# A change to a kernel

A Trainium2 kernel in Tile. Each change is traced through the code before it is run; then its result is given, and at the end why.

## The inputs

From the reference program:

~~~python
D_MODEL = 1024
BATCH = 1
SEQ = 512
DEPTH = 1
HEAD_DIM = 64
A_HEADS = 8
A_KV_HEADS = 2
B_HEADS = 8
B_KV_HEADS = 2
WINDOW = 128
BLOCK = 128
GRID_W = 64
ROPE_THETA = 10000.0
N_EXPERTS = 32
TOP_K = 4
D_FF = 1024
MOE_BLOCK = 128
SWIGLU_LIMIT = 7.0
SWIGLU_ALPHA = 1.702
LN_EPS = 1e-5
RMS_EPS = 1e-6
NEG_INF = -1e30
DN_ALPHA = (2.0 * DEPTH) ** 0.25
DN_BETA = (8.0 * DEPTH) ** -0.25
A_Q = A_HEADS * HEAD_DIM
A_KV = A_KV_HEADS * HEAD_DIM
B_Q = B_HEADS * HEAD_DIM
B_KV = B_KV_HEADS * HEAD_DIM
IN_SPLITS = (A_Q, A_KV, A_KV, B_Q, B_KV, B_KV, D_MODEL, D_MODEL)
IN_WIDTH = sum(IN_SPLITS)
IN_OFFSETS = tuple(int(o) for o in np.cumsum(IN_SPLITS)[:-1])
ALIBI_SLOPES = tuple(2.0 ** (-8.0 * (h + 1) / A_HEADS) for h in range(A_HEADS))
kernel_name = "hybrid_window_grid_attn_moe_deepnorm"
_drawn_inputs = setup_inputs
def setup_inputs(seed: int = 0) -> dict:
    key = jax.random.key(seed)
    ks = jax.random.split(key, 24)
    def nrm(k, shape, scale):
        return jax.random.normal(k, shape, jnp.float32) * scale
    col_scale = jnp.concatenate([
        jnp.ones((A_Q + A_KV,), jnp.float32), jnp.full((A_KV,), DN_BETA, jnp.float32),
        jnp.ones((B_Q + B_KV,), jnp.float32), jnp.full((B_KV,), DN_BETA, jnp.float32),
        jnp.ones((2 * D_MODEL,), jnp.float32)])
    return {
        "x": nrm(ks[0], (BATCH, SEQ, D_MODEL), 1.0),
        "ln0_g": 1.0 + nrm(ks[1], (D_MODEL,), 0.02),
        "ln0_b": nrm(ks[2], (D_MODEL,), 0.02),
        "w_in": nrm(ks[3], (DEPTH, D_MODEL, IN_WIDTH), D_MODEL ** -0.5) * col_scale,
        "a_sink": nrm(ks[4], (DEPTH, A_HEADS), 0.5),
        "b_q_norm": 1.0 + nrm(ks[5], (DEPTH, HEAD_DIM), 0.02),
        "b_k_norm": 1.0 + nrm(ks[6], (DEPTH, HEAD_DIM), 0.02),
        "w_branch_a": nrm(ks[7], (DEPTH, A_Q, D_MODEL), A_Q ** -0.5),
        "w_branch_b": nrm(ks[8], (DEPTH, B_Q, D_MODEL), B_Q ** -0.5),
        "w_out": nrm(ks[9], (DEPTH, D_MODEL, D_MODEL), D_MODEL ** -0.5 * DN_BETA),
        "ln1_g": 1.0 + nrm(ks[10], (DEPTH, D_MODEL), 0.02),
        "ln1_b": nrm(ks[11], (DEPTH, D_MODEL), 0.02),
        "w_router": nrm(ks[12], (DEPTH, D_MODEL, N_EXPERTS), D_MODEL ** -0.5),
        "b_router": nrm(ks[13], (DEPTH, N_EXPERTS), 0.01),
        "w_gate": nrm(ks[14], (DEPTH, N_EXPERTS, D_MODEL, D_FF), D_MODEL ** -0.5),
        "b_gate": nrm(ks[15], (DEPTH, N_EXPERTS, D_FF), 0.01),
        "w_up": nrm(ks[16], (DEPTH, N_EXPERTS, D_MODEL, D_FF), D_MODEL ** -0.5 * DN_BETA),
        "b_up": nrm(ks[17], (DEPTH, N_EXPERTS, D_FF), 0.01),
        "w_down": nrm(ks[18], (DEPTH, N_EXPERTS, D_FF, D_MODEL), D_FF ** -0.5 * DN_BETA),
        "b_down": nrm(ks[19], (DEPTH, N_EXPERTS, D_MODEL), 0.01),
        "ln2_g": 1.0 + nrm(ks[20], (DEPTH, D_MODEL), 0.02),
        "ln2_b": nrm(ks[21], (DEPTH, D_MODEL), 0.02),
    }
def setup_inputs(seed=0):
    import zlib
    import numpy as np
    out = dict(_drawn_inputs(seed))
    spreads = {}
    factors = {'a_sink': 26.327,
     'b_q_norm': 8.0,
     'b_k_norm': 8.0,
     'w_branch_b': 2.699,
     'b_router': 4.655,
     'b_gate': 27.399,
     'b_up': 33.217,
     'b_down': 8.0,
     'ln2_g': 8.728,
     'ln2_b': 8.124}
    for name, (base, spread) in spreads.items():
        noise = np.random.default_rng([zlib.crc32(name.encode()), seed]).standard_normal(out[name].shape)
        drawn = base * np.exp(spread * noise) if base else spread * noise
        out[name] = jnp.asarray(drawn.astype(out[name].dtype))
    for name, factor in factors.items():
        out[name] = (out[name] * factor).astype(out[name].dtype)
    return out
~~~

## The kernel

This version passes the check below. Parts that the changes do not touch are left out, as marked.

~~~python
import math
from contextlib import ExitStack
from itertools import chain
import concourse.bass as bass
import concourse.tile as tile
from concourse import mybir
from concourse._compat import with_exitstack
from concourse.bass import ds
F32 = mybir.dt.float32
F32R = mybir.dt.float32r
BF16 = mybir.dt.bfloat16
I32 = mybir.dt.int32
U32 = mybir.dt.uint32
AF = mybir.ActivationFunctionType
OP = mybir.AluOpType
AX = mybir.AxisListType
PSUM = bass.MemoryType.PSUM
DRAM = bass.MemoryType.DRAM
DM = 1024
T = 512
NT = T // 128
# ... lines 22 to 24 left out
NE = 32
# ... lines 26 to 34 left out
C_ID, C_IE, C_KB, C_RK, C_CAP, C_P, C_PM, C_IH, C_PH, C_KC, C_END = 0, 128, 160, 192, 224, 256, 257, 259, 260, 261, 262
SMALL = {e: e in (1, 27, 30, 31) or 2 <= e <= 24 and e % 2 == 0 for e in range(NE)} | {"o": False}
CAP = [64 if SMALL[e] else 128 for e in range(NE)]
class Stream:
# ... lines 39 to 46 left out
    def add(self, shape, load, halves):
# ... lines 48 to 62 left out
    def pump(self, at):
        self.load()
        while self.split < len(self.halves) and self.split <= min(at + self.look, self.limit):
# ... lines 66 to 76 left out
            self.low.tensor_tensor(l, src, h.bitcast(F32), op=OP.subtract)
# ... lines 78 to 94 left out
def hybrid_attention_moe(ctx: ExitStack, tc: tile.TileContext, x, ln0_g, ln0_b, w_in, a_sink, b_q_norm, b_k_norm,
# ... lines 96 to 116 left out
    ps = pool("ps", space=PSUM)
# ... lines 118 to 124 left out
    def split_to(h, l, src):
        nc.scalar.activation(h, src, AF.Copy)
        nc.vector.tensor_tensor(l, src, h.bitcast(F32), op=OP.subtract)
# ... lines 128 to 133 left out
    con = keep.tile([128, C_END], F32, name="con")
    ident = con[:, C_ID:C_ID + 128]
# ... lines 136 to 138 left out
    nc.sync.dma_start(con, consts)
# ... lines 140 to 143 left out
    nc.sync.dma_start(sink[:, 0], a_sink.to_broadcast([128, NH]))
    wi = w_in.rearrange("(k p) c -> p k c", p=128)
    def in_chunk(c0, mode):
# ... lines 147 to 152 left out
        return list(st.add((8, 256), load, halves))
# ... lines 154 to 160 left out
    for c in range(4):
# ... lines 162 to 165 left out
        h_br += st.add((8, 256), load, [(lambda r, i=i: r[:, 4 * i:4 * i + 4], hl((4, 256))) for i in range(2)])
    h_wo = []
    for c in range(4):
        v = w_out.rearrange("(k p) c -> p k c", p=128)[:, 2 * c:2 * c + 2]
        h_wo += st.add((2, DM), lambda raw, v=v: nc.sync.dma_start(raw, v),
# ... lines 171 to 179 left out
    def expert_chunks(w, e, ahead=False, behind=None):
        r = []
        for c in range(4):
            def load(raw, c=c):
                v = w[0, ds(expert_at(e), 1)]
                if SMALL[e]:
# ... lines 186 to 192 left out
            halves = [(lambda q, i=i: q[:, i:i + 1], None if SMALL[e] else hl((1, DM))) for i in range(2)]
            if behind is not None:
                r += st.use(behind + c, halves)
            else:
                r += st.add((2, DM), load, [] if ahead else halves)
        return r
    def load_gb(raw):
        for i, v in enumerate((ln2_g, ln2_b)):
            nc.sync.dma_start(raw[:, i], v.to_broadcast([128, DM]))
# ... lines 202 to 206 left out
    for e in range(NE + 1):
# ... lines 208 to 216 left out
        if e == NE - 1:
            before_y = len(st.chunks)
            h_g2 = st.add((2, DM), load_gb, [(lambda q: q, None)])[0]
            h_rank = {(r, q): st.add((2, DM), load_rank(r, q), [(lambda v: v, None)])[0]
                      for q in range(2) for r in range(4)}
    st.load()
    def rstd_of(r, var, s, eps):
# ... lines 224 to 227 left out
        nc.vector.tensor_scalar(v, var, s, eps, op0=OP.mult, op1=OP.add)
        nc.vector.reciprocal(r, v)
# ... lines 230 to 232 left out
        nc.vector.scalar_tensor_tensor(r, q, 1.5, r, op0=OP.add, op1=OP.mult)
# ... lines 234 to 250 left out
    def table(f):
        r = keep.tile([128, 1], F32, name="table", bufs=2)
        nc.scalar.activation(r, con[:, :1], f)
# ... lines 254 to 261 left out
    for i in range(2):
        for t, (r, nmr) in enumerate(stats):
            z = two(acc[:, t])[i]
            if t % 2:
                nc.vector.tensor_scalar(z, z, r, nmr, op0=OP.mult, op1=OP.add)
            else:
                nc.scalar.activation(z, z, AF.Identity, bias=nmr, scale=r)
    p = ps.tile([128, 32], F32, name="pp", bufs=2)
# ... lines 270 to 272 left out
    def h_turn(k):
        p = ps.tile([128, T], F32, name="s", bufs=3)
# ... lines 275 to 278 left out
        if k % 3 == 0:
            nc.vector.tensor_scalar(f, p, g, b, op0=OP.mult, op1=OP.add)
# ... lines 281 to 283 left out
        return lambda: nc.vector.tensor_tensor(hTL[:, k], f, hTH[:, k].bitcast(F32), op=OP.subtract)
    def proj_t(half, done):
        wh, wl = st.get(half)
        p = ps.tile([128, T], F32, name="pp", bufs=2)
# ... lines 288 to 293 left out
    def proj_k(halves, done, tag, bufs):
        p = [ps.tile([128, 2, 256], F32, name=tag, bufs=bufs) for _ in range(2)]
# ... lines 296 to 310 left out
    def key_stack(p, kk):
# ... lines 312 to 315 left out
        for g in range(2):
            a, b = halves64(g)
            nc.vector.tensor_tensor(kk[a, 2 + g], p[a], kk[a, g].bitcast(F32), op=OP.subtract)
            nc.vector.tensor_tensor(kk[b, 2 + g], p[a], kk[a, g].bitcast(F32), op=OP.subtract)
    def q_stack(p, q, h):
# ... lines 321 to 323 left out
        for g in range(2):
            a, b = halves64(g)
            nc.vector.tensor_tensor(q[b, h + g], p[a], q[a, h + g].bitcast(F32), op=OP.subtract)
    def att_scores(q, kk, pair, qb, banded, scale=None):
# ... lines 328 to 331 left out
        for i in range(2):
            h = 2 * pair + i
            s = ps.tile([128, T], F32, name="s", bufs=3)[:, :w]
# ... lines 335 to 338 left out
            if banded:
                c = (k0 - qb + 1) * 128
                nc.vector.tensor_tensor_reduce(e, s, bias[h][:, c:c + w], 1.0, sink[:, 1, h:h + 1], op0=OP.add,
                                               op1=OP.max, accum_out=mx[:, i:i + 1])
            else:
                nc.vector.reduce_max(mx[:, i:i + 1], s, AX.X)
# ... lines 345 to 352 left out
        if banded:
            es = hd.tile([128, 2], F32, name="es", bufs=3)
            nc.vector.tensor_tensor(es, sink[:, 0, 2 * pair:2 * pair + 2], nm, op=OP.add)
        sm = hd.tile([128, 2], F32, name="sm", bufs=3)
        for i in range(2):
            sc = SCALE if scale is None else scale[:, qb, 2 * pair + i:2 * pair + i + 1]
            nc.scalar.activation(P[i], S[i], AF.Exp, bias=nm[:, i:i + 1], scale=sc, accum_out=sm[:, i:i + 1])
        if banded:
            nc.scalar.activation(es, es, AF.Exp)
        return P, sm, es, k0, k1, g
    def att_divide(P, sm, es, *more):
        if es is not None:
            nc.vector.tensor_tensor(sm, sm, es, op=OP.add)
        nc.vector.reciprocal(sm, sm)
# ... lines 367 to 369 left out
    def att_turn(banded, P, k0, k1, g):
        PT = []
        for i, e in enumerate(P):
            p = ps.tile([128, NT, 128], F32, name="pt", bufs=2)
# ... lines 374 to 387 left out
    def attention(q, kk, v, oT, banded, prep=None, scale=None):
        units = [(qb, pair) for qb in range(NT) for pair in range(4)]
        S, U, po = {}, {}, None
        for n in range(len(units) + 2):
# ... lines 392 to 399 left out
            if n >= 2:
                ob, pair = units[n - 2]
                if pair == 0:
                    po = ps.tile([128, 4, 128], F32, name="o")
# ... lines 404 to 419 left out
    def v_turn(vt):
        p2 = ps.tile([128, NT, 128], F32, name="s", bufs=3)
# ... lines 422 to 424 left out
    pv = [ps.tile([128, T], F32, name="pt", bufs=2) for _ in range(2)]
# ... lines 426 to 451 left out
    table(AF.Exp)
# ... lines 453 to 459 left out
    for i in range(4):
        nc.gpsimd.dma_start(Y[i * T:(i + 1) * T].rearrange("(p r) d -> p (r d)", p=128),
                            zero[:, None].to_broadcast([128, 8, T]))
# ... lines 463 to 476 left out
    nc.gpsimd.dma_start(qkn[:, 0], b_q_norm.to_broadcast([128, HD]))
    nc.gpsimd.dma_start(qkn[:, 1], b_k_norm.to_broadcast([128, HD]))
# ... lines 479 to 481 left out
    for i in range(2):
        nc.vector.tensor_tensor(tab[i][:, :, 0], ropes[:, :, 0], qkn[:, i:i + 1].to_broadcast([128, NT, HD]), op=OP.mult)
# ... lines 484 to 492 left out
    def mean_square(dst, src):
# ... lines 494 to 496 left out
        nc.vector.reduce_sum(dst, d, AX.X)
    def rotate(eng, src, scale, i, t):
# ... lines 499 to 501 left out
        if scale is not None:
            eng.tensor_tensor(src, src, scale[:, :, None].to_broadcast(bc), op=OP.mult)
        for a in range(2):
            o, s_ = (v.rearrange("p n (h a d) -> p n h a d", a=2, d=16) for v in (u, src))
            w = tab[i][:, t, 1].rearrange("p (h a d) -> p h a d", a=2, d=16)[:, None, :, a]
            eng.tensor_tensor(o[:, :, :, a], s_[:, :, :, 1 - a], w.to_broadcast([128, n, 2, 16]), op=OP.mult)
        eng.tensor_tensor(src, src, tab[i][:, t, 0][:, None].to_broadcast(bc), op=OP.mult)
        eng.tensor_tensor(src, src, u, op=OP.add)
    sq = {}
    def q_done(c):
        def done(t, p):
# ... lines 513 to 517 left out
            if c:
                nc.vector.reduce_sum(rs[:, t, 0:8], sq[t].rearrange("p (n d) -> p n d", d=HD), AX.X)
        return done
    parts = {}
    def k_parts(t):
        d = parts["k", t] = hd.tile([128, 2, 2, 2, HD], F32R, name="kp", bufs=2)
        src = rk[:, t][:, :, None].to_broadcast([128, 2, 2, HD])
        nc.scalar.activation(d[:, :, 0], src, AF.Copy)
        nc.vector.tensor_tensor(d[:, :, 1], src, d[:, :, 0].bitcast(F32), op=OP.subtract)
    def k_turn(t):
        d = parts.pop(("k", t))
        p = ps.tile([128, 4, 128], F32R, name="pt", bufs=2)
# ... lines 530 to 533 left out
    def q_parts(t):
        parts[t] = []
        for i in range(2):
# ... lines 537 to 539 left out
            nc.vector.tensor_tensor(d[:, :, 1], r, d[:, :, 0].bitcast(F32), op=OP.subtract)
            parts[t].append(d)
    def q_turn(t):
        for i, d in enumerate(parts.pop(t)):
            p = ps.tile([128, 4, 128], F32R, name="pt", bufs=2)
# ... lines 545 to 576 left out
    table(AF.Exp)
# ... lines 578 to 606 left out
    for cc in range(4):
        for i, g in enumerate((gA, gB)):
            wh, wl = st.get(h_br[2 * cc + i])
            for c in (2 * cc, 2 * cc + 1):
                nc.scalar.activation(g[c], g[c], AF.Sigmoid)
                p = ps.tile([128, T], F32, name="s", bufs=3)
# ... lines 613 to 616 left out
        for c in (2 * cc, 2 * cc + 1):
            m = hd.tile([128, T], F32, name="f", bufs=2)
            nc.vector.tensor_tensor(m, gA[c], gB[c], op=OP.add)
            h, l = hd.tile([128, T], F32R, name=f"ga{c}"), hd.tile([128, T], F32R, name=f"gb{c}")
            nc.scalar.activation(h, m, AF.Copy, scale=1.0 / ALPHA)
            nc.vector.scalar_tensor_tensor(l, m, 1.0 / ALPHA, h.bitcast(F32), op0=OP.mult, op1=OP.subtract)
            M.append((h, l))
    for n, v in (("g1", ln1_g), ("b1", ln1_b)):
        for i in range(2):
            gv[n, i] = hd.tile([128, T], F32, name="P", bufs=4)
            nc.gpsimd.dma_start(gv[n, i], v[:, i * 512:i * 512 + 512].to_broadcast([128, 512]))
    wr = hd.tile([128, 2, KT, NE], F32, name="tab")
    nc.gpsimd.dma_start(wr[:, 0], w_router[0].rearrange("(k p) e -> p k e", p=128))
    nc.vector.tensor_tensor(wr[:, 1], wr[:, 0], cols[:, 2][:, :, None].to_broadcast([128, KT, NE]), op=OP.mult)
    cb = hd.tile([128, NE], F32, name="cb")
    nc.gpsimd.dma_start(cb, b_router.to_broadcast([128, NE]))
    p = ps.tile([128, NE], F32, name="o")
    for k in range(KT):
        nc.tensor.matmul(p, cols[:, 3, k:k + 1].to_broadcast([128, 128]), wr[:, 0, k], start=k == 0, stop=k == KT - 1)
    nc.vector.tensor_tensor(cb, p, cb, op=OP.add)
    iota_e = con[:, C_IE:C_IE + NE]
# ... lines 638 to 656 left out
    def z_turn(t):
        zt[t] = []
        for i in range(2):
            p = ps.tile([128, 4, 128], F32, name="pp", bufs=2)
# ... lines 661 to 664 left out
    def route(t):
        p = ps.tile([128, NE], F32, name="pp", bufs=2)
        for k in range(KT):
            nc.tensor.matmul(p, zt[t][k // 4][:, k % 4], wr[:, 1, k], start=k == 0, stop=k == KT - 1)
        nc.vector.tensor_tensor(lg[:, t], p, cb, op=OP.add)
        nc.vector.max(m8[:, t], lg[:, t])
        nc.vector.memset(m8[:, t, 4:], 3e38)
        nc.vector.match_replace(hot[:, t], m8[:, t], lg[:, t], -3e38)
        nc.vector.tensor_tensor(hotb[:, t], lg[:, t], hot[:, t], op=OP.not_equal)
    def affine(t):
        for i in range(2):
            a, eng = acc[:, t, i * 512:i * 512 + 512], nc.gpsimd
            eng.tensor_tensor(a, z[t][i], gv["g1", i], op=OP.mult)
            eng.tensor_tensor(a, a, gv["b1", i], op=OP.add)
        nc.gpsimd.dma_start(h1d[t * 128:t * 128 + 128], acc[:, t])
    def find(d, places, ts, eng, small=False):
        for t in ts:
            eng.tensor_scalar(d[:, t], cnt64 if small else cnt1, places[:, t:t + 1], None, op0=OP.is_equal)
    def places(t):
        p = ps.tile([128, NE], F32, name="pt", bufs=2)
        for u in range(t + 1):
            nc.tensor.matmul(p, tri if u == t else ones, hotb[:, u], start=u == 0, stop=u == t)
        nc.vector.scalar_tensor_tensor(posp[:, t], p, 1.0, hotb[:, t], op0=OP.add, op1=OP.mult)
        nc.vector.tensor_scalar(hot0[:, t], cnt1, posp[:, t, 0:1], None, op0=OP.is_equal)
# ... lines 689 to 692 left out
    oo = [[ps.tile([128, T], F32, name=n, bufs=b) for _ in range(2)] for n, b in (("pp", 2), ("pt", 2), ("s", 3))]
    oo.append([ps.tile([128, T], F32, name=n, bufs=b) for n, b in (("s", 3), ("o", 1))])
# ... lines 695 to 700 left out
    lg, hot = lh[:, 0], lh[:, 1]
    m8 = rp.tile([128, NT, 8], F32, name="m8")
    hotb = rp.tile([128, NT, NE], BF16, name="hotb")
    od = hd.tile([128, 2, 128], F32, name="PT", bufs=2)
    nc.gpsimd.dma_start(od, order)
    to = rp.tile([128, 2, 128], BF16, name="to")
# ... lines 707 to 712 left out
    posp = rp.tile([128, NT, NE], F32, name="posp")
    def hots_of(places, eng=nc.vector, n=0, pool=rp, small=False):
        d = pool.tile([128, NT, 128], BF16, name=f"hots{n % 2}")
        if places is not None:
            find(d, places, range(NT), eng, small)
        return d
    hots = {}
# ... lines 720 to 722 left out
    def selectors(turns, e0, e1):
        for h in range(2):
            nc.vector.tensor_scalar(es[:, h, e0:e1], turns[:, e0:e1], con[:, C_PM + h:C_PM + h + 1], None,
                                    op0=OP.is_equal)
    selectors(iota_e, 0, 1)
    raws = []
    for i in range(4):
        raws.append(hd.tile([128, T], F32, name=("u", "v", "f", "f")[i], bufs=(1, 1, 2, 2)[i])[:32])
        nc.gpsimd.dma_start(raws[i], (b_gate, b_up)[i // 2][0][:, i % 2 * T:i % 2 * T + T])
    def biases(i):
        if i > 1:
            nc.vector.tensor_scalar(raws[i], raws[i], 1.0, None, op0=OP.add)
        q = i % 2 * 64
        split_to(bgu[q:q + 32, i // 2], bgu[q + 32:q + 64, i // 2], raws[i])
    st.limit = h_wo[7]
    for k in range(4):
        w = st.get(h_wo[k])
        biases(k)
        for t in range(NT):
            mix(t, oo[t], k, w, False)
    wk = {k: st.get(h_wo[k]) for k in range(4, KT)}
    aux = rp.tile([128, NT, NE, 6], BF16, name="aux")
    for t in range(NT):
        nc.gpsimd.memset(aux[:, t, :, 0], 128.0 * t - BIG)
    nc.gpsimd.tensor_copy(aux[:, :, :, 1], con[:, C_P:C_P + 1][:, :, None].to_broadcast([128, NT, NE]))
    for t in range(NT):
        for k in range(4, KT):
            if k == 5 and t > 1:
                z_turn(t - 2)
                if t == 3:
                    places(0)
            if k == 7 and t > 1:
                route(t - 2)
            mix(t, oo[t], k, wk[k], k == KT - 1)
            if t == 3 and k < 6:
                st.limit = h_wo[7] + k - 3
                st.pump(st.limit)
        if t == 3:
            z_turn(2)
            places(1)
        norm(t, oo[t])
        if t < 3:
            affine(t)
    route(2)
    zp = [ps.tile([128, 4, 128], F32, name="s", bufs=3) for _ in range(2)]
    pick(0, True, False)
    pick(1, False, False)
    affine(3)
    z_turn(3)
    places(2)
    st.limit = h_wo[7] + 4
    st.pump(st.limit)
    route(3)
    pick(2, False, False)
    places(3)
    cnt = keep.tile([128, NE], F32, name="cnt")
    small = hd.tile([128, T], F32, name="u", bufs=1)
    key, kcol, cmp_, rk1 = small[:32, 0:32], small[:32, 32:33], small[:32, 64:96], small[:32, 96:97]
    atT = rp.tile([32, NE], F32, name="atT")
    def count(p):
        for t in range(NT):
            nc.tensor.matmul(p, ones, hotb[:, t], start=t == 0, stop=t == NT - 1)
        nc.vector.tensor_copy(cnt, p)
    p = ps.tile([128, NE + 1], F32, name="pt", bufs=2)
    for t in range(NT):
        nc.tensor.matmul(p[:, :NE], ones, hotb[:, t], start=t == 0, stop=False, skip_group_check=True)
    for t in range(NT):
        nc.tensor.matmul(p[:32, NE:], hotb[:, t], ones[:, :1], start=False, stop=t == NT - 1, skip_group_check=True)
    pick(3, False, True)
    nc.vector.scalar_tensor_tensor(key, p[:32, :NE], float(NE), con[:32, C_KB:C_KB + NE], op0=OP.mult, op1=OP.add)
    nc.vector.scalar_tensor_tensor(kcol, p[:32, NE:], float(NE), con[:32, C_KC:C_KC + 1], op0=OP.mult, op1=OP.add)
    nc.vector.tensor_scalar(cmp_, key, kcol, None, op0=OP.is_lt)
    nc.vector.reduce_sum(rk1, cmp_, AX.X)
    nc.vector.tensor_scalar(atT, con[:32, C_RK:C_RK + NE], rk1, None, op0=OP.is_equal)
    nc.vector.tensor_copy(cnt, p[:, :NE])
    pn = ps.tile([128, NE], F32, name="pp", bufs=2)
    nc.tensor.matmul(pn, con[:32, C_P:C_P + 1].to_broadcast([32, 128]), atT, start=True, stop=True)
    st.limit = 1 << 30
    close(hd)
    ax = pool("ax")
    mp = pool("mp")
    def turned(*names):
# ... lines 805 to 810 stand in the diff
    nc.vector.tensor_copy(turnI, pn[:1])
    nc.vector.tensor_copy(turns, pn)
    selectors(turns, 1, NE)
    st.known = before_y
    XT = {0: turned("xth", "xtl")}
    for k in range(KT):
        f = mp.tile([128, T], F32, name="rT")[:, k % 4 * 128:k % 4 * 128 + 128]
        g, b = (cols1[:, c, k:k + 1] for c in range(2))
        h, l = (d[:, k] for d in XT[0])
        nc.scalar.activation(h, zp[k // 4][:, k % 4], AF.Identity, bias=b, scale=g)
        nc.vector.tensor_scalar(f, zp[k // 4][:, k % 4], g, b, op0=OP.mult, op1=OP.add)
        nc.vector.tensor_tensor(l, f, h.bitcast(F32), op=OP.subtract)
    close(ps)
    ps = pool("pm", space=PSUM)
    def select(dst, n, hots, a, c0, c1):
        for t in range(NT):
            nc.tensor.matmul(dst, hots[:, t], a[:, t, c0:c1], start=t == 0, stop=t == NT - 1)
    def tokens_of(tok, p):
        nc.vector.scalar_tensor_tensor(tok, p[:, :, 0], BIG, p[:, :, 1], op0=OP.add, op1=OP.add)
    def weights_of(wgt, dest, p, tok, turns=("o",)):
        for i, e in enumerate(turns):
            nc.vector.scalar_tensor_tensor(dest[:, i:i + 1], p[:, i:i + 1, 5], float(2 * T if SMALL[e] else T),
                                           tok[:, i:i + 1], op0=OP.mult, op1=OP.add)
# ... lines 834 to 842 stand in the diff
        for i in range(n):
            select(p[:, i, :c], 1, hots[e0 + i], aux[:, :, e0 + i], 0, c)
        q = mp.tile([128, 2, 8], F32, name="picked", bufs=2)[:, :n, :c]
        nc.vector.tensor_copy(q, p[:, :n, :c])
        tokens_of(tokI[:, e0:e0 + n], q)
        for e in range(e0, e0 + n):
            if SMALL[e]:
                nc.vector.tensor_scalar(tokI[:, e:e + 1], tokI[:, e:e + 1], 2.0, con[:, C_IH:C_IH + 1], op0=OP.mult,
                                        op1=OP.add)
        weights_of(wgt[:, e0:e0 + n], dstI[:, e0:e0 + n], q, tokI[:, e0:e0 + n], range(e0, e0 + n))
    xg = mp.tile([128, DM], F32, name="xg0")
    nc.gpsimd.memset(xg, 0.0)
    def gather(x_, tok, small=False):
        src, n = (h1d[:].rearrange("r (h d) -> (r h) d", h=2), 2 * T) if small else (h1d[:], T)
        nc.gpsimd.indirect_dma_start(out=x_[:, :T] if small else x_, out_offset=None, in_=src,
                                     in_offset=bass.IndirectOffsetOnAxis(ap=tok, axis=0), bounds_check=n - 1,
                                     oob_is_err=False)
    def turn(h, l, src, i):
        p = ps.tile([128, 4, 128], F32, name="t", bufs=2)
        for j in range(4):
            nc.tensor.transpose(p[:, j], src[:, 4 * i + j::8], ident)
        split_to(h[:, 4 * i:4 * i + 4], l[:, 4 * i:4 * i + 4], p)
    st.slots(mp, 3)
    st.load()
    ew = keep.tile([128, NT, 2], F32, name="ew")
    R, RP = lh[:, 1], lh[:, 0]
    def by_expert(src, name):
        d = mp.tile([32, T], F32, name=name).rearrange("p (t c) -> p t c", t=NT)
        p = ps.tile([32, NT, 128], F32, name="t", bufs=2)
        for t in range(NT):
            nc.tensor.transpose(p[:, t], src[:, t], ident)
        nc.scalar.activation(d, p, AF.Copy)
        return d
    def by_turn(dst, src):
        p = ps.tile([128, NT, NE], F32, name="t", bufs=2)
# ... lines 878 to 892 stand in the diff
        nc.vector.tensor_copy(cnt64.rearrange("p (a b) -> p a b", a=2),
                              cnt1[:, None, :64].to_broadcast([128, 2, 64]))
    def weights_of_experts():
        rb["r"] = by_expert(R, "rT")
    def weights_by_turn():
        by_turn(RP, rb["r"])
    def parts_by_turn():
        tmp = mp.tile([128, 3, NT, NE], F32, name="y")
        tmp, a, b = tmp[:, 0], tmp[:, 1], tmp[:, 2]
        nc.vector.tensor_copy(a, hotb)
        for d in (1, 2, 4, 8, 16):
            nc.vector.tensor_copy(b[:, :, :d], a[:, :, :d])
            nc.vector.tensor_tensor(b[:, :, d:], a[:, :, d:], a[:, :, :NE - d], op=OP.add)
            a, b = b, a
        nc.vector.tensor_tensor(aux[:, :, :, 5], a, hotb, op=OP.subtract)
        nc.vector.tensor_copy(aux[:, :, :, 2], RP)
# ... lines 909 to 914 stand in the diff
        o = ps.tile([128, T], F32, name=f"{name}0")
        for j, half in enumerate(halves):
            for f in at.get(j, ()):
                f()
            w = st.get(half)
            if j == 0 and sel is not None:
                nc.tensor.matmul(o, sel, bgu[:, q], start=True, stop=False, skip_group_check=True)
            for i in range(2):
                nc.tensor.matmul(o[64 * i:64 * i + 64], xt(j), w[:, 0, i * 512:i * 512 + 512],
                                 start=j == 0 and sel is None, stop=j == 7, skip_group_check=True)
            st.done(half)
        return o
    def products(halves, xt, sel, q, name, at, get=None):
        o = [ps.tile([128, T], F32, name=f"{name}{i}") for i in range(2)]
        for j, half in enumerate(halves):
            for f in at.get(j, ()):
                f()
            wh, wl = (get or st.get)(half)
            for i in range(2):
                s = slice(i * 512, i * 512 + 512)
                if j == 0 and sel is not None:
                    nc.tensor.matmul(o[i], sel[i], bgu[:, q], start=True, stop=False)
                mm3(o[i], xt[0][:, j], xt[1][:, j], wh[:, 0, s], wl[:, 0, s], j == 0 and sel is None, j == 7)
        return o
    def silu(e):
        if SMALL[e]:
            G[e] = mp.tile([128, T], F32, name="sg")
            nc.scalar.activation(G[e], PG[e], AF.Silu, scale=GLU_A)
            return
        G[e] = mp.tile([128, DM], F32, name="sg")
        for i in range(2):
            nc.scalar.activation(G[e][:, i * 512:i * 512 + 512], PG[e][i], AF.Silu, scale=GLU_A)
    def act(e, i):
        s = slice(i * 512, i * 512 + 512)
        u = PU[e] if SMALL[e] else PU[e][i]
        nc.vector.tensor_scalar(u, u, -6.0, 8.0, op0=OP.max, op1=OP.min)
        nc.vector.scalar_tensor_tensor(G[e][:, s], G[e][:, s], GLU_MAX, u, op0=OP.min, op1=OP.mult)
    def result(o, w, to, dest):
        y = mp.tile([128, DM], F32, name="y")
        for i in range(2):
            nc.scalar.activation(y[:, i * 512:i * 512 + 512], o[i], AF.Copy, scale=w)
        nc.gpsimd.indirect_dma_start(out=to[:], out_offset=bass.IndirectOffsetOnAxis(ap=dest, axis=0), in_=y,
                                     in_offset=None, bounds_check=4 * T - 1, oob_is_err=False)
    def result64(o, w, dest):
        y = mp.tile([128, T], F32, name="y")
        nc.scalar.activation(y, o, AF.Copy, scale=w)
        nc.gpsimd.indirect_dma_start(out=Y[:].rearrange("r (h d) -> (r h) d", h=2),
                                     out_offset=bass.IndirectOffsetOnAxis(ap=dest, axis=0), in_=y,
                                     in_offset=None, bounds_check=8 * T - 1, oob_is_err=False)
    PG, PU, PD = {}, {}, {}
    def sel_of(e):
        if SMALL[e]:
            return sel64[e]
        return [es[:, q, e:e + 1].to_broadcast([128, 128]) for q in range(2)]
    sel64 = {}
    def turned64(d, src):
        p = ps.tile([128, 4, 128], F32, name="t", bufs=2)
        for b in range(4):
            nc.tensor.transpose(p[:, b], src[:, b:T:4], ident)
        nc.scalar.activation(d, p, AF.Copy)
        return lambda j: d[:, j % 4, j // 4 * 64:j // 4 * 64 + 64]
    def x_turn(e, i):
        if e < NE:
            if SMALL[e]:
                if i:
                    return
                sel64[e] = mp.tile([128, 128], F32R, name="bd" if e == 1 else "xtl")
                nc.scalar.activation(sel64[e].rearrange("p (a b) -> p a b", a=2),
                                     es[:, :, e:e + 1].to_broadcast([128, 2, 64]), AF.Copy)
                XT[e] = turned64(mp.tile([128, 4, 128], F32, name="y" if e == 1 else "xth"), xg)
                i = 1
            else:
                if i == 0:
                    XT[e] = turned("xth", "xtl")
                turn(*XT[e], xg, i)
            if i == 1 and e + 1 < NE:
                gather(xg, tokI[:, e + 1:e + 2], SMALL[e + 1])
    def a_turn(e, i):
        if SMALL[e]:
            if i == 0:
                AT[e] = turned64(mp.tile([128, 4, 128], F32, name="xth" if e == NE - 1 else "ath"), G[e])
            return
        if i == 0:
            AT[e] = turned("ath", "atl")
        turn(*AT[e], G[e], i)
    def r_turn():
        rb["b"] = mp.tile([32, DM], F32, name="bd")
        nc.gpsimd.dma_start(rb["b"], b_down[0])
    def base(t, i):
        p = ps.tile([128, T], F32, name="t", bufs=2)
        s = slice(i * 512, i * 512 + 512)
        nc.tensor.matmul(p, rb["r"][:, t], rb["b"][:, s], start=True, stop=True)
        nc.vector.scalar_tensor_tensor(acc[:, t, s], acc[:, t, s], ALPHA, p, op0=OP.mult, op1=OP.add)
    def add_rank(r, t, src):
        nc.gpsimd.dma_start(acc[:, t], src[r * T + t * 128:r * T + t * 128 + 128], accum_op=OP.add)
    def add_chunk(r, q):
        v = st.get(h_rank[r, q])
        for t in (2 * q, 2 * q + 1):
            nc.vector.tensor_tensor(acc[:, t], acc[:, t], v[:, t % 2], op=OP.add)
        st.done(h_rank[r, q])
    lastT, lastY, lastP = {}, {}, {}
    def last_turn(e):
        if not lastT:
            d = mp.tile([128, 2, NT, 128], F32, name="bd")
            lastT.update({i: d[:, i] for i in range(2)})
        p = ps.tile([128, NT, 128], F32, name="t", bufs=2)
        for t in range(NT):
            nc.tensor.transpose(p[:, t], posp[:, t, e:e + 1].to_broadcast([128, 128]), ident)
        nc.vector.tensor_scalar(lastT[e % 2], p, con[:, C_PH:C_PH + 1], None, op0=OP.is_equal)
    def last_result(e):
        lastY[e] = mp.tile([128, T], F32, name="y" if e % 2 else "sg")
        nc.scalar.activation(lastY[e], PD[e], AF.Copy, scale=wgt[:, e:e + 1])
    def last_acc(t, part=range(2)):
        for i in part:
            n, b = ((("u0", 1), ("u1", 1)), (("d1", 1), ("g1", 1)), (("t", 2), ("t", 2)), (("g0", 1), ("d0", 1)))[t][i]
            lastP[t, i] = ps.tile([128, T], F32, name=n, bufs=b)
            nc.tensor.matmul(lastP[t, i], ident, two(acc[:, t])[i], start=True, stop=False, skip_group_check=True)
    def last_add(e, t, part=range(2)):
        for i in part:
            s = slice(64 * i, 64 * i + 64)
            nc.tensor.matmul(lastP[t, i], lastT[e % 2][s, t], lastY[e][s], start=False, stop=e == NE - 1,
                             skip_group_check=True)
    eb = ax.tile([128, 3, NB + 1], F32, name="eb")
    ct = ax.tile([1, 1 + NB], I32, name="ct")
    def blocks():
        nov = mp.tile([128, T], F32, name="rT")[:, :4 * NE].rearrange("p (a b) -> p a b", a=4)
        x = nov[:, 3]
        nc.vector.tensor_tensor(x, cnt, con[:, C_CAP:C_CAP + NE], op=OP.subtract)
        nc.vector.tensor_scalar(nov[:, 0], x, 0.0, None, op0=OP.is_gt)
        for c in (128.0, 256.0, 384.0):
            nc.vector.scalar_tensor_tensor(nov[:, 0], x, c, nov[:, 0], op0=OP.is_gt, op1=OP.add)
        a, b = nov[:, 1], nov[:, 2]
        nc.vector.tensor_copy(a, nov[:, 0])
        for d in (1, 2, 4, 8, 16):
            nc.vector.tensor_copy(b[:, :d], a[:, :d])
            nc.vector.tensor_tensor(b[:, d:], a[:, d:], a[:, :NE - d], op=OP.add)
            a, b = b, a
        nc.vector.tensor_tensor(b, a, nov[:, 0], op=OP.subtract)
        nc.vector.scalar_tensor_tensor(b, b, 128.0, con[:, C_CAP:C_CAP + NE], op0=OP.mult, op1=OP.subtract)
        blk = mp.tile([128, DM], F32, name="bd")[:, :NB * NE].rearrange("p (a b) -> p a b", b=NE)
        of = mp.tile([128, DM], F32, name="y")[:, :NB * NE].rearrange("p (a b) -> p a b", b=NE)
        bc = [128, NB, NE]
        num = iota_e[:, :NB, None]
        nc.vector.tensor_tensor(blk, a[:, None].to_broadcast(bc), num.to_broadcast(bc), op=OP.is_le)
        nc.vector.reduce_sum(eb[:, 0, :NB, None], blk, AX.X)
        nc.vector.tensor_tensor(blk, eb[:, 0, :NB, None].to_broadcast(bc), iota_e[:, None].to_broadcast(bc),
                                op=OP.is_equal)
        nc.vector.tensor_tensor(of, blk, b[:, None].to_broadcast(bc), op=OP.mult)
        nc.vector.reduce_sum(eb[:, 1, :NB, None], of, AX.X)
        nc.vector.scalar_tensor_tensor(eb[:, 1, :NB], iota_e[:, :NB], 128.0, eb[:, 1, :NB], op0=OP.mult,
                                       op1=OP.subtract)
        nc.vector.tensor_tensor(of, blk, turns[:, None].to_broadcast(bc), op=OP.mult)
        nc.vector.reduce_sum(eb[:, 2, :NB, None], of, AX.X)
        nc.vector.tensor_copy(ct[:, 0:1], a[:1, NE - 1:NE])
        nc.vector.tensor_copy(ct[:, 1:], eb[:1, 2, :NB])
    def kind(e):
        return products64 if SMALL[e] else products
    def gates_of(e, at):
        PG[e] = kind(e)(HG[e], XT[e], sel_of(e), 0, "g", at)
    def ups_of(e, at):
        at[0] = [lambda: silu(e)]
        PU[e] = kind(e)(HU[e], XT[e], sel_of(e), 1, "u", at)
# ... lines 1077 to 1093 stand in the diff
                at[2] = [lambda: start(f + 3, n)]
                at[4] = [lambda: choose(f + 3, n)]
            if f == 3:
                at[1] = [r_turn]
            if 4 <= f < 8:
                at[3] = [lambda: base(f - 4, 0)]
                at[5] = [lambda: base(f - 4, 1)]
            ups_of(f, at)
            at = {5: [lambda: x_turn(e + 2, 0)], 6: [lambda: x_turn(e + 2, 1)]}
            if e == NE - 3:
                at[2] = [lambda: last_turn(f)]
            if e == NE - 2:
                at = {2: [lambda: a_turn(f, 0)], 4: [lambda: last_turn(f)]}
        else:
            at = {6: [lambda: table(AF.Sqrt)]}
        PD[e] = kind(e)(HD_[e], AT[e], None, None, "d", at)
        if e >= NE - 2:
            last_result(e)
        elif SMALL[e]:
            result64(PD[e], wgt[:, e:e + 1], dstI[:, e:e + 1])
        else:
            result(PD[e], wgt[:, e:e + 1], Y, dstI[:, e:e + 1])
        if e == NE - 3:
            st.known = 1 << 30
            st.load()
        if e == NE - 2:
            gb = st.get(h_g2)
            for q in range(2):
                for r in range(4):
                    add_chunk(r, q)
                for t in (2 * q, 2 * q + 1):
                    part = range(2 if t < 3 else 1)
                    last_acc(t, part)
                    last_add(e, t, part)
    def slot(dtype):
        p, tag = st.free.pop(0)
        return p.tile([128, 2, DM], dtype, name=tag, bufs=1)
    st.free = [f for f in st.free if f[0] is not mp]
    res = [f[:, i] for f in (slot(F32), slot(F32)) for i in range(2)]
    def ln2_norm(ts, of):
        for t, (r, nmr) in zip(ts, ln_scale(row_stats([of(t) for t in ts]))):
            for a, z in zip(of(t), two(res[t])):
                nc.scalar.activation(z, a, AF.Identity, bias=nmr, scale=r)
    def ln2_affine(t):
        for i in range(2):
            nc.vector.tensor_tensor(two(res[t])[i], two(res[t])[i], two(gb[:, 0])[i], op=OP.mult)
            eng = nc.vector if 2 * t + i > 4 else nc.gpsimd
            eng.tensor_tensor(two(res[t])[i], two(res[t])[i], two(gb[:, 1])[i], op=OP.add)
        nc.sync.dma_start(out[t * 128:t * 128 + 128], res[t])
    for t in range(NT):
        if t == 3:
            last_acc(t, [1])
            last_add(NE - 2, t, [1])
        last_add(NE - 1, t)
    for t in (0, 2):
        ln2_norm((t, t + 1), lambda t: [lastP[t, i] for i in range(2)])
    for t in range(NT):
        ln2_affine(t)
    n_over = nc.values_load(ct[:1, 0:1], min_val=0, max_val=NB)
    with tc.If(n_over > 0):
        for t in range(NT):
            for i in range(2):
                nc.vector.tensor_copy(two(acc[:, t])[i], lastP[t, i])
    close(ps, mp)
    with tc.If(n_over > 0):
        mp, ps = pool("lp"), pool("lps", space=PSUM)
        Y2 = dram.tile([4 * T, DM], F32, name="Y2")
        zero = mp.tile([128, DM], F32, name="y")
        nc.vector.memset(zero, 0.0)
        for i in range(16):
            nc.gpsimd.dma_start(Y2[i * 128:i * 128 + 128], zero)
        xg = mp.tile([128, DM], F32, name="xg0")
        nc.gpsimd.memset(xg, 0.0)
        with tc.For_i(0, n_over, 1) as i:
            eng = [mybir.EngineType.SP]
            e = nc.values_load(ct[:1, ds(i + 1, 1)], engines=eng, min_val=0, max_val=NE - 1)
            col = mp.tile([128, 3], F32, name="col")
            for j in range(3):
                nc.vector.tensor_copy(col[:, j:j + 1], eb[:, j, ds(i, 1)])
            oh = mp.tile([128, NE], F32, name="oh")
            nc.vector.tensor_scalar(oh, iota_e, col[:, 0:1], None, op0=OP.is_equal)
            pe = mp.tile([128, NT, NE], F32, name="pe")
            nc.vector.tensor_tensor(pe, posp, oh[:, None].to_broadcast([128, NT, NE]), op=OP.mult)
            pl = mp.tile([128, NT], F32, name="pl")
            nc.vector.reduce_sum(pl[:, :, None], pe, AX.X)
            nc.vector.tensor_scalar(pl, pl, col[:, 1:2], None, op0=OP.subtract)
            ae = mp.tile([128, NT, 6, NE], F32, name="ae")
            nc.vector.tensor_tensor(ae, aux.rearrange("p t e c -> p t c e"),
                                    oh[:, None, None].to_broadcast([128, NT, 6, NE]), op=OP.mult)
            a8 = mp.tile([128, NT, 6], F32, name="a8")
            nc.vector.reduce_sum(a8[:, :, :, None], ae, AX.X)
            ab = mp.tile([128, NT, 6], BF16, name="ab")
            nc.vector.tensor_copy(ab, a8)
            p = ps.tile([128, 1, 6], F32, name="t", bufs=2)
            select(p[:, 0], 1, hots_of(pl, pool=mp), ab, 0, 6)
            q = mp.tile([128, 1, 6], F32, name="picked")
            nc.vector.tensor_copy(q, p)
            ti, di = (mp.tile([128, 1], I32, name=f"i{j}") for j in range(2))
            w1 = mp.tile([128, 1], F32, name="w1")
            tokens_of(ti, q)
            weights_of(w1, di, q, ti)
            gather(xg, ti)
            sel = mp.tile([128, 2], F32R, name="sel")
            nc.vector.tensor_tensor(sel, con[:, C_PM:C_PM + 2], col[:, 2:3].to_broadcast([128, 2]), op=OP.is_equal)
            def fetch(w):
                def get(j):
                    raw = mp.tile([128, DM], F32, name="raw", bufs=3)
# ... lines 1201 to 1206 left out
            for j in range(2):
                turn(*xt, xg, j)
            sb = [sel[:, q:q + 1].to_broadcast([128, 128]) for q in range(2)]
# ... lines 1210 to 1214 left out
            for j in range(2):
                a_turn("o", j)
# ... lines 1217 to 1224 left out
        close(ps, mp)
_INS = ["x", "ln0_g", "ln0_b", "w_in", "a_sink", "b_q_norm", "b_k_norm", "w_branch_a", "w_branch_b", "w_out", "ln1_g",
        "ln1_b", "w_router", "b_router", "w_gate", "b_gate", "w_up", "b_up", "w_down", "b_down", "ln2_g", "ln2_b"]
def _tables():
# ... lines 1229 to 1239 left out
    c[:, C_IH] = i // 64
# ... lines 1241 to 1244 left out
    turns = [e for e in range(1, NE) if SMALL[e]] + [e for e in range(1, NE) if not SMALL[e]] + [0]
# ... lines 1246 to 1269 left out
~~~

## The check

Each version is built for the chip and then run in the instruction-level simulator with its race detector on. The run must end, and the outputs must be finite and agree with the reference within bounds. A version can fail by a data race, a semaphore race, a deadlock, NaN or inf, wrong values, a read of memory that it has not written, or a refusal by the build. The simulator fills memory that was never written with NaN and refuses most reads of bytes that still belong to an earlier tile. Tile gives a tile its slot at its first write; tiles of one tag take their slots in the order in which the code first writes them, while other ready work may be reordered; a deadlock over slots is found when the kernel is built.

## Change 1, to the kernel above

~~~diff
--- before.py
+++ after.py
@@ -805,6 +805,7 @@
         return [mp.tile([128, 8, 128], F32R, name=n) for n in names]
     tokI = ax.tile([128, NE], I32, name="tokI")
     dstI = ax.tile([128, NE], I32, name="dstI")
+    tok1 = ax.tile([128, 1], I32, name="tok1")
     wgt = ax.tile([128, NE], F32, name="wgt")
     turnI = ax.tile([1, NE], I32, name="turnI")
     turns = ax.tile([128, NE], F32, name="turns")
@@ -834,9 +835,17 @@
         nc.vector.tensor_scalar(wgt, p[:, :, 2], 1.0 / GLU_A, None, op0=OP.mult)
         for j in (3, 4):
             nc.vector.scalar_tensor_tensor(wgt, p[:, :, j], 1.0 / GLU_A, wgt, op0=OP.mult, op1=OP.add)
-    def start(e0, n):
+    def start(e0, n, eng=None):
         for e in range(e0, e0 + n):
-            hots[e] = hots_of(posp[:, :, e], nc.gpsimd, e, small=SMALL[e])
+            hots[e] = hots_of(posp[:, :, e], eng or nc.gpsimd, e, small=SMALL[e])
+    def first_tokens():
+        p = ps.tile([128, 1, 2], F32, name="t", bufs=2)
+        select(p[:, 0], 1, hots[1], aux[:, :, 1], 0, 2)
+        q = mp.tile([128, 2, 8], F32, name="picked", bufs=2)[:, :1, :2]
+        nc.vector.tensor_copy(q, p)
+        tokens_of(tok1, q)
+        nc.vector.tensor_scalar(tok1, tok1, 2.0, con[:, C_IH:C_IH + 1], op0=OP.mult, op1=OP.add)
+        gather(xg, tok1, True)
     def choose(e0, n):
         c = 6
         p = ps.tile([128, 2, 8], F32, name="t", bufs=2)
@@ -878,15 +887,16 @@
         for t in range(NT):
             nc.tensor.matmul(p[:, t], src[:, t], atT, start=True, stop=True)
         nc.vector.tensor_copy(dst, p)
-    nc.vector.tensor_tensor(R, lg, m8[:, :, 0:1].to_broadcast([128, NT, NE]), op=OP.subtract)
-    nc.scalar.activation(R, R, AF.Exp)
-    nc.vector.tensor_tensor(R, R, hotb, op=OP.mult)
-    nc.vector.reduce_sum(ew[:, :, 0:1], R, AX.X)
-    nc.vector.reciprocal(ew[:, :, 1:2], ew[:, :, 0:1])
-    nc.vector.tensor_tensor(R, R, ew[:, :, 1:2].to_broadcast([128, NT, NE]), op=OP.mult)
     rb = {}
     def places_of_experts():
         rb["p"] = by_expert(posp, "rT")
+    def weights():
+        nc.vector.tensor_tensor(R, lg, m8[:, :, 0:1].to_broadcast([128, NT, NE]), op=OP.subtract)
+        nc.scalar.activation(R, R, AF.Exp)
+        nc.vector.tensor_tensor(R, R, hotb, op=OP.mult)
+        nc.vector.reduce_sum(ew[:, :, 0:1], R, AX.X)
+        nc.vector.reciprocal(ew[:, :, 1:2], ew[:, :, 0:1])
+        nc.vector.tensor_tensor(R, R, ew[:, :, 1:2].to_broadcast([128, NT, NE]), op=OP.mult)
     def places_by_turn():
         by_turn(posp, rb.pop("p"))
         nc.vector.tensor_scalar(hotb, posp, 0.0, None, op0=OP.is_gt)
@@ -909,6 +919,7 @@
         nc.vector.tensor_tensor(tmp, RP, aux[:, :, :, 2], op=OP.subtract)
         nc.vector.tensor_copy(aux[:, :, :, 3], tmp)
         nc.vector.tensor_tensor(aux[:, :, :, 4], tmp, aux[:, :, :, 3], op=OP.subtract)
+    def turns_counted():
         count(ps.tile([128, NE], F32, name="t", bufs=2))
     AT, G, U = {}, {}, {}
     def products64(halves, xt, sel, q, name, at):
@@ -1077,17 +1088,15 @@
         act(e, 0)
         if not SMALL[e]:
             act(e, 1)
-    def first_rows():
-        choose(0, 2)
-        gather(xg, tokI[:, 1:2], SMALL[1])
-        start(2, 1)
-    gates_of(0, {1: [places_of_experts], 2: [places_by_turn, weights_of_experts, lambda: start(0, 2)],
-                 3: [weights_by_turn], 4: [parts_by_turn], 6: [first_rows]})
-    ups_of(0, {1: [lambda: choose(2, 1)], 2: [lambda: start(3, 2)], 4: [lambda: choose(3, 2)], 6: [lambda: x_turn(1, 0)]})
+    gates_of(0, {1: [places_of_experts, weights],
+                 4: [places_by_turn, lambda: start(1, 1, nc.vector), lambda: start(0, 1), weights_of_experts],
+                 5: [first_tokens], 6: [weights_by_turn], 7: [parts_by_turn]})
+    ups_of(0, {2: [turns_counted, lambda: choose(0, 2), lambda: start(2, 2)], 5: [lambda: choose(2, 1), lambda: start(4, 1)],
+               6: [lambda: x_turn(1, 0)]})
     for e in range(NE):
         f = e + 1
         if f < NE:
-            gates_of(f, {1: [blocks] if f == 10 else [], 5: [lambda: a_turn(e, 0)], 6: [lambda: a_turn(e, 1)]})
+            gates_of(f, {1: [blocks] if f == 10 else [], 3: [lambda: choose(3, 2)] if f == 1 else [], 5: [lambda: a_turn(e, 0)], 6: [lambda: a_turn(e, 1)]})
             at = {}
             n = min(2, NE - 3 - f)
             if f % 2 == 0 and n > 0:
~~~

### Trace

1. Hunks, in order.
 - 805: new tile `tok1` `[128, 1]` I32 in pool `ax`.
 - 834: `start` gains `eng`. New `first_tokens` uses one `ps` tile of tag "t" (bufs=2), one `mp` tile of tag "picked" (bufs=2), `hots[1]`, `aux[:, :, 1]` columns 0 to 1, `tok1` and `xg`.
 - 878: six instructions that build `R` and `ew` move from straight-line code into `weights()`.
 - 909: the call of `count` leaves `parts_by_turn` and becomes `turns_counted()`.
 - 1077: `first_rows` goes, the schedules of `gates_of(0)` and `ups_of(0)` change, and `choose(3, 2)` moves to `gates_of(1)` at j=3.

2. Space and shape of `tok1`. It adds one int per partition, or one padded slot; the sum cannot be formed from the printed lines and the growth is tiny. It is written by `tokens_of(tok1, q)`, which reads `p[:, :, 0]` of a `[128, 1, 2]` view, so both operands and the output are `[128, 1]`. All 128 partitions are written before `tensor_scalar` and `gather` read them.

3. The new call order inside `gates_of(0)`:
 - j=1: `places_of_experts`, `weights`
 - j=4: `places_by_turn`, `start(1,1,vector)`, `start(0,1)`, `weights_of_experts`
 - j=5: `first_tokens`
 - j=6: `weights_by_turn`
 - j=7: `parts_by_turn`

 `ups_of(0)` then runs:
 - j=0: `silu(0)`, put in by `ups_of`
 - j=2: `turns_counted`, `choose(0,2)`, `start(2,2)`
 - j=5: `choose(2,1)`, `start(4,1)`
 - j=6: `x_turn(1,0)`

 `products` fires `at.get(j, ())` for eight halves, so a hook at 7 does fire if HG[0] holds eight halves; `j == 7` as the stop condition agrees with that count.

4. Does `weights()` still see by-expert data? It multiplies `R` by `hotb`, and `places_by_turn` overwrites `hotb` with `nc.vector.tensor_scalar(hotb, posp, 0.0, None, op0=OP.is_gt)`. `weights` is at j=1 and that write at j=4, so the by-expert `hotb` is read. `lg` is `lh[:, 0]`, which is also `RP`; `by_turn(RP, rb["r"])` writes it at j=6, after `weights` has read `lg`. `R` is `lh[:, 1]`, which is also `hot`; its printed readers are in `route`, long before. `weights_of_experts` reads `R` at j=4, after j=1. `m8[:, :, 0:1]` keeps the top logit, because `route` sets only columns 4 onwards to 3e38. The values are those of the straight-line version.

5. Tag "rT" and `rb`. `rb["p"]` is the first tile, read by the matmuls of `by_turn(posp, rb.pop("p"))` at j=4. `rb["r"]` is the second, first written later in the same j=4 list. One slot is enough: the second waits for matmuls that do not depend on it. `rb["r"]` lives until `base` reads it at f=4 to 7, and the next "rT" is in `blocks` at f=10. No cycle is seen.

6. Does `start(1, 1, nc.vector)` have its inputs? `find` compares `cnt64` with `posp[:, t, 1]`. `cnt64` is written at the end of `places_by_turn`, and `posp` is by turn after `by_turn`. Both precede it in the j=4 list. The operation is a `tensor_scalar` with a per-partition pointer, all operands in SBUF; VectorE does the same compare in `hots_of`'s default form. `hots[1]` takes tag "hots1", `hots[0]` "hots0", so swapping their order does not cross one tag.

7. `first_tokens` reads `aux` before `parts_by_turn` has filled columns 2 to 5. Is that an unwritten read? `select(..., 0, 2)` takes only `a[:, t, 0:2]`. Column 0 was written by `nc.gpsimd.memset(aux[:, t, :, 0], 128.0 * t - BIG)` and column 1 by `nc.gpsimd.tensor_copy(aux[:, :, :, 1], ...)`, for all 32 turns. These columns are the same for every turn, so reordering does not alter them. No NaN enters.

8. The value of `tok1`. For a filled place in token tile t, partition r, the sum is 128t - BIG and r; adding BIG gives 128t + r. The next line gives 2·token + `con[:, C_IH]`, with `C_IH` equal to `i // 64`: half 0 for partitions 0 to 63 and half 1 above. That is what `choose` computes for `tokI[:, 1]` when `SMALL[1]` is true, and it is true. An empty place sums to 0, yields BIG, is doubled, and goes out of bounds against `bounds_check=n - 1`; `oob_is_err=False` skips it. BIG's value is in an omitted line, but the same doubling reaches `tokI`. Skipped rows of `xg` hold the zeros of `nc.gpsimd.memset(xg, 0.0)`.

9. The matmul into `p[:, 0]`. Four steps over t have start at t=0 and stop at t=3, two fp32 columns in a bank of its own. The PSUM page of the Trainium skill says a first matmul clears the whole bank's bits on the quadrants written; no other open group shares this bank, because "t" tiles are bank-padded and g0, g1, u0, u1, d0, d1 and two "t" make eight. `tensor_copy(q, p)` matches `[128, 1, 2]` on both sides.

10. Slots of "t". The sequence is places_of_experts, by_turn, by_expert, first_tokens, by_turn, count, choose(0,2), choose(2,1), x_turn(1), and choose(3,2) in the next gate. Each is written by TensorE and drained by one copy that needs no later tile of the tag. `count` drains to `cnt` alone. So a slot wait here always looks backward.

11. Slots of "hots0" and "hots1":
 - hots[1] and hots[0] are read by `first_tokens` and `choose(0,2)`.
 - `start(2,2)` writes hots[2] over hots0 and hots[3] over hots1, after that `choose`.
 - `choose(2,1)` reads hots[2]; `start(4,1)` then writes hots[4] into hots0.
 - `choose(3,2)` at f=1, j=3 reads hots[3] and hots[4].
 - f=2: `start(5,2)` at j=2 writes hots[5] and hots[6], after both were read.
 - f=4 continues with 7 and 8; the last is f=28 with n=min(2, 1)=1, start(31,1). All 32 turns are covered.

12. Are `tokI`, `wgt` and `dstI` written before use? `x_turn(1,0)` reads `xg` from `first_tokens`, then gathers with `tokI[:, 2:3]`, written by `choose(2,1)` at j=5, before j=6. `x_turn(2, ...)` in `PD[0]` gathers with `tokI[:, 3:4]`, and `choose(3,2)` ran in `gates_of(1)`, which precedes `PD[0]`. `x_turn(3)` in `PD[1]` needs `tokI[:, 4]`, present. `result(PD[0], wgt[:, 0:1], ...)` follows `choose(0,2)`.

13. Does `choose(0,2)` have all six columns of `aux`? `parts_by_turn` writes 2 to 5 at gates j=7; `choose` runs at ups j=2. `tmp` of tag "y" is dead before `XT[1]` takes "y" at ups j=6, and the "y" of `result` for e=0 comes after `gates_of(1)` and `ups_of(1)` have read `XT[1]`.

14. `count` after the move. It sums `hotb`, which is by turn from j=4 and not written again by printed code, so `cnt` is the by-turn count. Its reader is `blocks`, at f=10. `parts_by_turn` only reads `hotb`.

15. Could `gather(xg, tok1, True)` overtake the zero fill or the transposes? The write of `xg` by the gather is a tracked access after `memset`; `turned64(..., xg)` reads afterwards, and the next gather into `xg` is traced after those transposes. The DMA page of the Trainium skill warns that a queue does not order DMAs; here the order rests on the tracked accesses of tiles `xg`, `tok1` and `h1d`.

16. Leftover names. `first_rows` has no remaining use in the printed code. In `gates_of(f, {...})` the keys 1, 3, 5, 6 are distinct, and `choose` is called at once, so no late binding matters. The new schedule for `ups_of(0)` has no key 0, which `ups_of` sets itself.

17. Weighing. No fault was met. The riskiest new access is the early read of `aux` in `first_tokens`, closed by `select(p[:, 0], 1, hots[1], aux[:, :, 1], 0, 2)` together with the two gpsimd writes of columns 0 and 1. Next is `hotb` in `weights()`, closed by j=1 against j=4. Remaining doubt lies in the omitted stream code and the unsummed space. The forecast is a pass.

Verdict before the run: it passes the check (chance of passing: 92 in 100).

### Result

The version passed the check. It also gave the right result on a Trainium2 chip.

## Why change 1 passed

A near version read memory that it had not written, or went out of bounds:

~~~text
RuntimeError: Attempt to read data for sbuf tensor wgt_3881 (id: 564) accessed memory that's potentially conflicting with
  - kp_3798 (line 663, id: 553)
~~~

From that version to this one:

~~~diff
--- before.py
+++ after.py
@@ -1089,11 +1089,13 @@
         if not SMALL[e]:
             act(e, 1)
-    gates_of(0, {1: [places_of_experts, weights], 4: [places_by_turn, lambda: start(1, 1, nc.vector), weights_of_experts],
-                 5: [first_tokens, lambda: start(2, 1)], 6: [weights_by_turn], 7: [parts_by_turn]})
-    ups_of(0, {2: [turns_counted], 4: [lambda: choose(1, 2), lambda: start(3, 2)], 6: [lambda: x_turn(1, 0)]})
+    gates_of(0, {1: [places_of_experts, weights],
+                 4: [places_by_turn, lambda: start(1, 1, nc.vector), lambda: start(0, 1), weights_of_experts],
+                 5: [first_tokens], 6: [weights_by_turn], 7: [parts_by_turn]})
+    ups_of(0, {2: [turns_counted, lambda: choose(0, 2), lambda: start(2, 2)], 5: [lambda: choose(2, 1), lambda: start(4, 1)],
+               6: [lambda: x_turn(1, 0)]})
     for e in range(NE):
         f = e + 1
         if f < NE:
-            gates_of(f, {1: [blocks] if f == 10 else [lambda: choose(3, 2)] if f == 1 else [], 5: [lambda: a_turn(e, 0)], 6: [lambda: a_turn(e, 1)]})
+            gates_of(f, {1: [blocks] if f == 10 else [], 3: [lambda: choose(3, 2)] if f == 1 else [], 5: [lambda: a_turn(e, 0)], 6: [lambda: a_turn(e, 1)]})
             at = {}
             n = min(2, NE - 3 - f)
~~~

The easiest place to break is turn 0's own columns of `wgt`, `tokI` and `dstI`. `first_tokens` takes over the early gather for turn 1, so turn 0 needs no token index for a gather: `XT[0]` is built from `zp`. Yet `result(PD[e], wgt[:, e:e + 1], Y, dstI[:, e:e + 1])` still reads column 0 at e=0. Here `lambda: start(0, 1)` builds `hots[0]`, and `lambda: choose(0, 2)` at j=2 of `ups_of(0)` writes columns 0 and 1, before `PD[0]`. Then `choose(2, 1)` and `choose(3, 2)` write columns 2 to 4.

The near version called `choose(1, 2)` and `choose(3, 2)`, with no `start(0, 1)`: columns 1 to 4 were written, column 0 never. Its message reports a read of `wgt` that still meets bytes of `kp`, a tile of pool `hd`. The code does `close(hd)` and then opens `ax`, which holds `wgt`. The likely read is `scale=w` in `result` for e=0; the message names the tiles but not the instruction.

The rule comes from the check's description: most reads of bytes that still belong to an earlier tile are refused. `first_tokens` is safe as well: it selects only columns 0 and 1 of `aux`, filled before, and keeps its result in `tok1`.

The trace in hindsight. The forecast was right, and step 12 decided it: "`result(PD[0], wgt[:, 0:1], ...)` follows `choose(0,2)`", together with the turn coverage in step 11. One step has a false detail. Step 5 says "`rb["p"]` is the first tile" of tag "rT"; the loop that fills `XT[0]` already writes `mp.tile([128, T], F32, name="rT")` for each k, so `rb["p"]` follows those. Its conclusion stands, since those tiles are read within that loop. The result settles for the check the doubts in step 17 about the unsummed space and the omitted stream code. The value of `BIG` in step 8 rested on a left-out line.

To carry over. When a software-pipelined prologue is regrouped, list which columns each call of `start` and `choose` covers and match them with every later reader, including turn 0, whose result still needs its weight and destination although it gathers nothing.
